# A change to a kernel

A Trainium2 kernel in raw Bass for eight cores. Each change is traced through the code before it is run; then its result is given, and at the end why.

## The inputs

From the reference program:

~~~python
D_MODEL = 1024
BATCH = 8
SEQ = 2048
DEPTH = 1
CHUNK = 128
A_GROUPS = 8
A_GROUP_DIM = D_MODEL // A_GROUPS
A_WIDTH = A_GROUPS * A_GROUP_DIM
B_HEADS = 16
B_HEAD_DIM = D_MODEL // B_HEADS
B_WIDTH = B_HEADS * B_HEAD_DIM
DILATED_PATTERNS = ((128, 1), (512, 4), (2048, 16))
N_BRANCHES = 2
D_FF = 4 * D_MODEL
EPS = 1e-6
IN_SPLITS = (A_WIDTH, 2 * A_WIDTH, 2 * A_WIDTH + B_WIDTH, 2 * A_WIDTH + 2 * B_WIDTH,
             2 * A_WIDTH + 3 * B_WIDTH, 2 * A_WIDTH + 3 * B_WIDTH + D_MODEL)
IN_COLS = 2 * A_WIDTH + 3 * B_WIDTH + N_BRANCHES * D_MODEL
kernel_name = "hybrid_gmlp_dilated_alibi_block"
def setup_inputs(seed: int = 0) -> dict:
    key = jax.random.key(seed)
    ks = jax.random.split(key, 20)
    f32 = jnp.float32
    def nrm(k, shape, scale):
        return jax.random.normal(k, shape, f32) * scale
    def gain(k, n):
        return 1.0 + nrm(k, (DEPTH, n), 0.02)
    return {
        "x": nrm(ks[0], (BATCH, SEQ, D_MODEL), 1.0),
        "norm_mix_pre": gain(ks[1], D_MODEL),
        "w_in": nrm(ks[2], (DEPTH, D_MODEL, IN_COLS), D_MODEL ** -0.5),
        "b_gate": nrm(ks[3], (DEPTH, N_BRANCHES, D_MODEL), 0.02),
        "ln_v_g": gain(ks[4], A_WIDTH),
        "ln_v_b": nrm(ks[5], (DEPTH, A_WIDTH), 0.02),
        "w_s": nrm(ks[6], (DEPTH, A_GROUPS, CHUNK, CHUNK), 0.5 * CHUNK ** -0.5),
        "b_s": 1.0 + nrm(ks[7], (DEPTH, A_GROUPS, CHUNK), 0.02),
        "w_a_proj": nrm(ks[8], (DEPTH, A_WIDTH, D_MODEL), A_WIDTH ** -0.5),
        "w_b_proj": nrm(ks[9], (DEPTH, B_WIDTH, D_MODEL), B_WIDTH ** -0.5),
        "w_out": nrm(ks[10], (DEPTH, D_MODEL, D_MODEL), D_MODEL ** -0.5),
        "norm_mix_post": gain(ks[11], D_MODEL),
        "norm_ffn_pre": gain(ks[12], D_MODEL),
        "w_ff1": nrm(ks[13], (DEPTH, D_MODEL, D_FF), D_MODEL ** -0.5),
        "w_ff2": nrm(ks[14], (DEPTH, D_FF, D_MODEL), D_FF ** -0.5),
        "norm_ffn_post": gain(ks[15], D_MODEL),
    }
~~~

## The kernel

This version passes the check below. Parts that the changes do not touch are left out, as marked.

~~~python
import math
from contextlib import ExitStack
import numpy as np
import ml_dtypes
import concourse.bass as bass
import concourse.mybir as mybir
from concourse.bass_utils import run_bass_kernel_spmd
F32 = mybir.dt.float32
BF16 = mybir.dt.bfloat16
AF = mybir.ActivationFunctionType
ALU = mybir.AluOpType
EPS = 1e-6
SEQ = 2048
DM = 1024
NCORES = 8
NHP = 8
K = 1024
class Stream:
    def __init__(self, e):
        self.e = e
        self.past = {}
    def wait_ge(self, sem, v):
        if v > self.past.get(id(sem), 0):
            self.e.wait_ge(sem, v)
            self.past[id(sem)] = v
FIRST = ("w6 g0 w16 t0 w4 t1 w4 t2 w4 t3 w6 k0 t4 q0 t5 w4 t6 v0 t7 v1 k1 t8 q1 t9 t10 v2 t11 v3 k2 t12 q2 t13 t14 v4 t15 v5 "
         "k3 q3 v6 v7").split()
# ... lines 28 to 34 stand in the diff
    PJ += [("v", _hp // 2 + 1, 4 * (_hp % 2) + _w) for _w in range(4)]
    for _w in range(4):
        PJ += [("k", _hp + 1, _w), ("q", _hp + 1, _w)]
for _w in range(4):
    PJ += [("k", 7, _w), ("q", 7, _w)]
NRAW = 7
PJ += [("r", n, hf) for n in range(NRAW) for hf in range(2)]
PJI = {t: i for i, t in enumerate(PJ)}
FBASE = [NFIRST + 12 * hp for hp in range(7)] + [NFIRST + 12 * 6 + 8]
# ... lines 44 to 50 stand in the diff
def fill_of(hp, k):
    a = FBASE[hp] + sum(FILL[hp][:k])
    return list(range(a, a + FILL[hp][k]))
def width(p, blocks):
    if p == 0:
        return 512 if blocks[1] < 15 else 384
    if p == 1:
        return 512 if blocks[1][1] < 3 else 384
    return 512
UORD = (0, 2, 1, 3, 4, 5, 6, 7)
UU = [(g, w) for g in UORD for w in range(4)]
UPE = ("u0 u1 u2 u3 a7 a8 u4 u5 u6 u7 u8 u9 u10 u11 a9 u12 a10 u13 B0 a11 u14 a12 u15 a13 a14 a15 u16 u17 u18 "
       "m0 m1 u19 m2 m3 u20 m4 m5 u21 m6 m7 u22 m8 m9 u23 m10 m11 u24 m12 m13 u25 m14 m15 u26 m16 m17 u27 m18 m19 u28 m20 m21 "
       "u29 m22 m23 u30 m24 m25 u31 m26 m27 p0.0 m28 m29 p0.1 m30 m31 p0.3").split()
UACT = ("u0 u1 a0 u2 a1 u3 a2 i0 a3 i1 a4 i2 u4 a5 u5 i3 u6 a6 u7 i4 u8 a7 u9 i5 u10 a8 u11 i6 a9 i7 u12 i8 a10 u13 i9 a11 i10 u14 a12 "
        "i11 u15 a13 i12 a14 i13 a15 i14 u16 u17 i15").split() + ["u%d" % k for k in range(18, 32)]
UDVE = ("S0 S1 W0 N0 S2 W1 N1 S3 N2 S4 N3 S5 N4 S6 N5 S7 N6 S8 N7 S9 N8 S10 N9 B0 S11 N10 X0 X1 S12 N11 X2 X3 S13 N12 X4 X5 S14 N13 X6 X7 "
        "S15 N14 N15").split()
UBANK = [(2, 3, 0, 1)[k % 4] for k in range(12)] + [0, 1, 0, 1] + [(4, 5, 0, 1, 2, 3)[k % 6] for k in range(16)]
def abank(n):
    return (6, 7) if n % 2 else (4, 5)
GPE = []
for _it in range(28):
    if _it == 0:
# ... lines 75 to 94 stand in the diff
    if i < 11:
        return ((4, 5), (0, 1), (6, 7))[(i - 4) % 3]
    return ((4, 5), (6, 7))[i % 2]
def tbank(i):
    return 3 if i <= 4 else 2 + i % 2
def rounds(g0):
    r = []
    for R in range(g0, 18):
        for g, j in ((R, 0), (R - 2, 5), (R - 1, 3), (R, 1), (R - 2, 6), (R - 1, 4), (R, 2)):
# ... lines 104 to 113 stand in the diff
def ring_slot(idx):
    return idx if idx < 4 else (0, 1, 2, 4, 3)[(idx - 4) % 5]
def ring_index(s, kind, n):
    return 30 * s + n if kind == 1 else 30 * s + 16 + n
def build_nc():
    nc = bass.Bass("TRN2", target_bir_lowering=False)
    def din(name, shape, dt=F32):
        return nc.dram_tensor(name, list(shape), dt, kind="ExternalInput").ap()
    x_d = din("x", [SEQ, DM])
    wqk_d = din("w_qk", [NHP, 128, 2048])
    wv_d = din("w_vb", [4, 128, 2048])
    wva_d = din("w_va", [4, 128, 2048])
    wu_d = din("w_u", [8, 128, 1024])
# ... lines 127 to 138 left out
    vscr_d = nc.dram_tensor("v_scr", [4, 4, 128, 4, 384], BF16).ap()
# ... lines 140 to 157 left out
    def ps(b):
        return psall[:, b, :]
# ... lines 160 to 180 left out
    wqk = [buf("wqk%d" % i, o * K, [8, 256]) for i, o in enumerate((144, 148, 60))]
# ... lines 182 to 198 left out
    wu = [buf("wu%d" % i, o * K, [8, 128]) for i, o in enumerate((132, 134, 140, 142, 128, 130, 136, 138))]
# ... lines 200 to 207 left out
    gv = [buf("gv%d" % i, o * K, [1024], F32) for i, o in enumerate((188, 192, 124))]
    hTc = [buf("hTc%d" % i, o * K, [8, 128]) for i, o in enumerate((64, 66, 68, 70, 92, 104, 160, 198, 200, 202))]
    tmpm = [buf("tmpm%d" % i, (204 + i) * K, [512]) for i in range(2)]
    raw = [buf("raw%d" % i, o * K, [1024], F32) for i, o in enumerate((112, 120, 128, 136, 88, 100, 72))]
# ... lines 212 to 218 left out
    xo = [buf("xo%d" % i, o * K, [1024], F32) for i, o in enumerate((176, 180, 144, 48, 52, 56, 60))]
    xslot = [0, 1, 2, 3, 4, 5, 6, 0, 1, 3, 4, 5, 6, 0, 1, 3]
    xn3 = [buf("xn3_%d" % i, o * K, [1024]) for i, o in enumerate((202, 44))]
# ... lines 222 to 224 left out
    junk5 = [buf("junk5%d" % i, o * K, [1024]) for i, o in enumerate((148, 36))]
    junk6 = [buf("junk6%d" % i, o * K, [1024]) for i, o in enumerate((150, 38))]
    tp = [buf("tp%d" % i, o * K, [1024], F32) for i, o in enumerate((40, 32))]
# ... lines 228 to 231 left out
    RO = [152, 160, 168, 192, 184]
    r1 = [buf("r1_%d" % i, o * K, [7, 4, 128]) for i, o in enumerate(RO)]
    r2 = [buf("r2_%d" % i, o * K, [8, 512]) for i, o in enumerate(RO)]
    sn = [buf("sn%d" % i, o * K, [512], F32) for i, o in enumerate((144, 146, 148, 150, 128, 130, 132, 134, 136, 138, 140, 142))]
# ... lines 236 to 239 left out
    XI = {}
# ... lines 241 to 245 left out
    XUSE = [(s, o, p) for s in range(2) for o in (5, 6) for p in range(4)]
    xi_nth = {u: sum(1 for v in XUSE[:i] if XI[v] == XI[u]) for i, u in enumerate(XUSE)}
# ... lines 248 to 260 left out
    d_x1, d_ra, d_rb = sems("d_x1", 7), sems("d_ra", 5), sems("d_rb", 5)
# ... lines 262 to 264 left out
    s_pj, s_pc, s_k0, s_k1, s_s, s_ex, s_mk, s_pt0, s_pt1, s_ln, s_rx, s_nm = [
        sem("s_" + n) for n in ("pj", "pc", "k0", "k1", "s", "ex", "mk", "pt0", "pt1", "ln", "rx", "nm")]
# ... lines 267 to 270 left out
    s_o, s_os, s_or, s_op, s_oa, s_oq, s_o2, s_on, s_ot, s_oc = [
        sem("s_" + n) for n in ("o", "os", "or", "op", "oa", "oq", "o2", "on", "ot", "oc")]
    s_f = sems("s_f", 7)
    s_sn1, s_sn2, s_sn3, s_re, s_e0, s_e1, s_e2, s_rl, s_hd, s_ts = [
        sem("s_" + n) for n in ("sn1", "sn2", "sn3", "re", "e0", "e1", "e2", "rl", "hd", "ts")]
    s_w2, s_sb, s_s1, s_ac, s_fs, s_ga, s_fr, s_fi = [sem("s_" + n) for n in ("w2", "sb", "s1", "ac", "fs", "ga", "fr", "fi")]
# ... lines 277 to 280 left out
    def conv_entry(i):
# ... lines 282 to 284 left out
        c = slice(2048 * h, 2048 * h + 2048)
        return w2b_d[q][:, c], w2_d[q][:, c]
    def tensor(e):
        s = Stream(e)
        def mm(out, l, r, start, stop):
            return e.matmul(out, lhsT=l, rhs=r, start=start, stop=stop, skip_group_check=True)
# ... lines 291 to 298 left out
        def transposes(bk, src):
            pbf = ps(bk).bitcast(BF16)
            for kc in range(8):
                t = e.transpose(out=pbf[:, 128 * kc:128 * kc + 128], in_=src[:, 128 * kc:128 * kc + 128], identity=ident[:])
            return t
        def project(G):
            kind, a, b = PJ[G]
            bk = (7, 6)[G % 2]
            s.wait_ge(s_gb, 2)
            s.wait_ge(s_pc, G - 1)
            if kind in "kq":
# ... lines 310 to 312 left out
                for kc in range(8):
                    m = mm(ps(bk), wqk_of(a)[:, kc, 128 * j:128 * j + 128], hT[:, kc, 512 * b:512 * b + 512], kc == 0, kc == 7)
            elif kind == "v":
                s.wait_ge(d_wv[a % 2], 16 * (a // 2 + 1))
                for u in range(2):
                    i = 2 * b + u
                    wait_tile(i)
                    for kc in range(8):
                        m = mm(ps(bk)[:, 256 * u:256 * u + 256], hT[:, kc, 128 * i:128 * i + 128], wvb[a % 2][:, kc, :], kc == 0 and u == 0, kc == 7)
            else:
                s.wait_ge(s_hc, a + 1)
                s.wait_ge(d_wva, 64)
                for kc in range(8):
                    m = mm(ps(bk), hTc[a][:, kc, :], wva[:, kc, 512 * b:512 * b + 512], kc == 0, kc == 7)
# ... lines 327 to 329 left out
        def scores(n):
# ... lines 331 to 338 left out
            for i, blk in enumerate(blocks):
                for hh in range(2):
                    rows = slice(64 * hh, 64 * hh + 64)
# ... lines 342 to 352 left out
                    t = mm(psall[:, sb + hh, n0:n0 + nn], kk, qq, i == 0, i == len(blocks) - 1)
            t.then_inc(s_s, 1)
        def pv(hp, c):
            idx, d, sd, hj = 4 * hp + c, hp % 2, (hp // 2) % 2, hp % 2
            s.wait_ge(s_nm, 2 * idx)
            s.wait_ge(d_v0[d], 64 * (hp // 2 + 1))
            s.wait_ge(d_v1[d], 16 * (hp // 2 + 1))
            def out(hh, m0, mn):
                return ps(4 + hh).rearrange("p (a m) -> p a m", a=4)[:, :, m0:m0 + mn]
            for j in range(8):
                s.wait_ge(s_mk, 20 * hp + j + 1)
                for i, blk in enumerate((2 * j, 2 * j + 1)):
                    w = 16 if blk < 15 else 8
                    for hh in range(2):
                        r = PT0[(8 * hp + j) % NP0][:, hh, 256 * i + 4 * w * c:256 * i + 4 * w * c + 4 * w]
                        m = mm(out(hh, 8 * blk, w), V0[d][:, blk, 64 * hh:64 * hh + 128], r.rearrange("p (a m) -> p a m", a=4),
                               blk == 0, False)
                if c == 3:
                    m.then_inc(s_pt0, 1)
            for n2 in range(2):
                s.wait_ge(s_mk, 20 * hp + 8 + 3 * c + n2 + 1)
                for i in range(2):
                    b = 2 * n2 + i
                    w = 64 if b < 3 else 32
                    for hh in range(2):
                        r = PT12[(3 * idx + n2) % NP12][:, hh, 256 * i:256 * i + 4 * w]
                        m = mm(out(hh, 32 * b, w), V1[d][:, 4 * c + b, 64 * hh:64 * hh + 128], r.rearrange("p (a m) -> p a m", a=4), False, False)
                m.then_inc(s_pt1, 1)
            s.wait_ge(s_mk, 20 * hp + 8 + 3 * c + 3)
            for a in range(4):
                for hh in range(2):
                    m = mm(ps(4 + hh)[:, 128 * a:128 * a + 128], stg[sd][:, 4 * c + a, hj, 64 * hh:64 * hh + 128],
                           PT12[(3 * idx + 2) % NP12][:, hh, 128 * a:128 * a + 128], False, a == 3)
            m.then_inc(s_pt1, 1)
        G = 0
        for t in FIRST:
            n = int(t[1:])
            if t[0] == "w":
                s.wait_ge(s_pi, 1)
                for _ in range(n):
                    mm(ps(2), warm[:, 0:128], warm[:], True, True)
            elif t[0] == "g":
                s.wait_ge(s_vi, 2)
                s.wait_ge(d_grow, 16)
                for hf in range(2):
                    mm(ps(6 + hf), ones1[0:1, :], grow[0:1, 512 * hf:512 * hf + 512], True, True).then_inc(s_gn, 1)
            elif t[0] == "t":
                s.wait_ge(d_c0, 32)
                s.wait_ge(s_xn, n + 1)
                if n >= 4:
                    wait_tile(n - 4)
                transposes((4, 5, 0, 1)[n % 4], xn[n % NXN]).then_inc(s_tr, 1)
            else:
                project(G)
                G += 1
        for hp in range(NHP):
            for k in range(10):
                scores(20 * hp + 2 * k)
                scores(20 * hp + 2 * k + 1)
                for G in fill_of(hp, k):
# ... lines 413 to 420 stand in the diff
        srcs = (hT, hT, yaT, ybT)
        rot = [(int(t[1:3]), int(t[4])) for t in GPE if t[0] == "p" and t[1:3] in ("28", "29", "30", "31")]
        def gate_done(it, j):
            s.wait_ge((s_th[0], s_th[1], s_m2, s_m3)[j], it + 1)
        def gate_product(it, j):
            cb, w = it // 4, it % 4
            if it < 28:
                bk = 4 * (it % 2) + j
                if it < 2:
                    used = [k for k in range(32) if UBANK[k] == bk]
                    if used:
                        s.wait_ge(s_ug, used[-1] + 1)
# ... lines 433 to 436 left out
            else:
                r = rot.index((it, j))
                bk = r % 3
                if r >= 3:
                    gate_done(*rot[r - 3])
                else:
                    gate_done(26, bk)
# ... lines 444 to 448 left out
            for kc in range(8):
                m = mm(ps(bk), wg[cb % 2][:, j, kc, :], srcs[j][:, kc, 512 * w:512 * w + 512], kc == 0, kc == 7)
            m.then_inc(s_gp[j], 1)
        for t in UPE:
            n = int(t[1:].split(".")[0])
            if t[0] == "p":
                gate_product(n, int(t[-1]))
            elif t[0] == "u":
                g, w = UU[n]
                bk = UBANK[n]
                before = [k for k in range(n) if UBANK[k] == bk]
                if before:
                    s.wait_ge(s_ug, before[-1] + 1)
                elif bk < 4:
# ... lines 463 to 465 left out
                if bk in (4, 5):
                    s.wait_ge(s_ge, 2 * 14 + 2)
                s.wait_ge(*((d_wu[g // 2], 32) if g < 4 else (d_wu[2], 64)))
                for kc in range(8):
                    m = mm(ps(bk), wu[g][:, kc, :], hT[:, kc, 512 * w:512 * w + 512], kc == 0, kc == 7)
                m.then_inc(s_u, 1)
            elif t[0] == "a":
# ... lines 473 to 478 left out
                for hf in range(2):
                    if n >= 9:
                        s.wait_ge(s_ge, 2 * (n - 2) + hf + 1)
                    for kc in range(8):
                        m = mm(ps(abank(n)[hf]), hc[:, kc, :], wva[:, kc, 512 * hf:512 * hf + 512], kc == 0, kc == 7)
                    m.then_inc(s_va, 1)
            elif t[0] == "B":
# ... lines 486 to 488 left out
                for hf in range(2):
                    mm(ps(2 + hf), onesf[:], wsTf[:, 512 * hf:512 * hf + 512], True, True).then_inc(s_gn, 1)
            else:
# ... lines 492 to 496 left out
                po = ps(6 + n % 2).rearrange("p (t b m) -> p t b m", t=16, b=4)
                for bi in range(4):
                    m = mm(po[:, :, bi, :], gc[:, (4 * n4 + bi + 6) % 16, 128 * g:128 * g + 128], wsT[:, g, :].rearrange("p (t m) -> p t m", t=16),
                           bi == 0, bi == 3)
                m.then_inc(s_gm, 1)
        def ffn1(n, j, ba, bb):
            h, g = n // 16, n % 16
            n1, n2 = slice(1024 * h, 1024 * h + 512), slice(1024 * h + 512, 1024 * h + 1024)
            idx = ring_index(h, 1, g)
            wt = r1[ring_slot(idx)]
            first = [i for i in range(idx + 1) if ring_slot(i) == ring_slot(idx)]
            s.wait_ge(d_ra[ring_slot(idx)], 16 * len(first))
            if j >= 2 and j != 5:
                s.wait_ge(d_rb[ring_slot(idx)], 16 * len([i for i in first if i % 30 < 16]))
            bk = (ba, bb, ba, bb, ba, ba, bb)[j]
# ... lines 512 to 525 left out
            for kc in range(4):
                r = (h2T[:, kc, n1], h2T[:, 4 + kc, n1], TB[:, 1, kc, :], TB[:, 0, kc, :], h2T[:, kc, n2], TB[:, 2, kc, :], h2T[:, 4 + kc, n2])[j]
                m = mm(ps(bk), wt[:, WSTEP[j], kc, :], r, j in (0, 1, 3) and kc == 0, kc == 3)
            m.then_inc(s_f[j], 1)
        def out_proj(i, q):
            hf = q // 2
            if q == 0:
# ... lines 533 to 535 left out
                bk = obank(i)
                before = [k for k in range(i) if obank(k) == bk]
                if before:
                    s.wait_ge(s_oa if before[-1] < NEARLY else s_op, before[-1] + 1)
                elif bk == (4, 5):
                    gate_done(27, 0)
                    gate_done(27, 1)
                elif bk == (6, 7):
# ... lines 544 to 548 left out
            for kc in range(4 * (q % 2), 4 * (q % 2) + 4):
                m = mm(ps(obank(i)[hf]), merged[:, kc, 128 * i:128 * i + 128], wout[:, kc, 512 * hf:512 * hf + 512], kc == 0, kc == 7)
# ... lines 551 to 563 left out
        for t in GPE:
            if t[0] == "p":
                gate_product(int(t[1:].split(".")[0]), int(t[-1]))
            elif t[0] == "o":
                i = int(t[1:].split(":")[0])
                for q in (int(t[-1]),) if ":" in t else range(4):
                    out_proj(i, q)
            elif t[0] == "t":
                out_transpose(int(t[1:]))
            else:
                n, j = int(t[1:].split(".")[0]), int(t[-1])
                if j < 2:
                    if n == 0:
                        s.wait_ge(s_op, 9)
                    else:
                        s.wait_ge(s_re if j == 0 else s_e2, n)
                ffn1(n, j, 0, 1)
        A = {"A11": lambda g, c: hid[:, g, 0, c], "A12": lambda g, c: hid[:, g, 1, c],
             "A22": lambda g, c: hid[:, g, 1, 512 + c.start:512 + c.stop],
# ... lines 583 to 593 stand in the diff
                        s.wait_ge(s_re if j == 0 else s_e2, n - 3)
                    elif h == 0:
                        if ba == 4:
                            s.wait_ge(s_op, 15)
                        elif ba == 6:
                            s.wait_ge(s_op, 16)
                        elif ba == 0:
                            s.wait_ge(s_re if j == 0 else s_e2, NMIX)
                        else:
# ... lines 603 to 639 stand in the diff
            return e.activation(out=out, in_=src, func=AF.Square, accum_out=acc)
        s.wait_ge(s_vi, 1)
        e.activation(out=stat[:, 63:64], in_=stat[:, 62:63], func=AF.Exp)
        for t in FIRST_ACT:
            n = int(t[1:])
            if t[0] == "s":
                s.wait_ge(d_x[n % NX], 16 * (n // NX + 1))
                s.wait_ge(s_sq, n)
                square(junk[:], xt[n % NX][:], stat[:, n:n + 1]).then_inc(s_sq, 1)
            else:
                s.wait_ge(s_tr, n + 1)
                e.activation(out=hT[:, :, 128 * n:128 * n + 128], in_=ps((4, 5, 0, 1)[n % 4]).bitcast(BF16).rearrange("p (k t) -> p k t", k=8),
                             func=AF.Copy).then_inc(s_hta, 1)
# ... lines 653 to 658 left out
            lo = 64 * hh
            s.wait_ge(s_pt1, 3 * idx + 3)
            s.wait_ge(s_nm, 2 * (idx - 2) + 2)
            e.activation(out=Lr[idx % 2][lo:lo + 64, :], in_=psr(4 + hh, 64 - lo, 128 - lo), func=AF.Ln).then_inc(s_ln, 1)
        def rexp(idx):
            s.wait_ge(s_ln, 2 * idx + 2)
            e.activation(out=Lr[idx % 2][:], in_=Lr[idx % 2][:], func=AF.Exp, scale=-1.0).then_inc(s_rx, 1)
        for hp in range(NHP):
            for k in range(10):
                n = 20 * hp + 2 * k
                exp(n)
                if k in (1, 2) and hp:
                    ln(4 * hp - 1, k - 1)
# ... lines 672 to 679 stand in the diff
        ln(31, 0)
        ln(31, 1)
        rexp(31)
        for t in UACT:
            n = int(t[1:])
            if t[0] == "u":
                g, w = UU[n]
                s.wait_ge(s_u, n + 1)
                e.activation(out=yaT[:, g, 512 * w:512 * w + 512], in_=ps(UBANK[n]), func=AF.Gelu_apprx_tanh).then_inc(s_ug, 1)
            elif t[0] == "a":
                s.wait_ge(s_gc, n - 2)
                for hf in range(2):
                    hs = slice(512 * hf, 512 * hf + 512)
                    if n < NRAW:
                        s.wait_ge(s_pc, PJI["r", n, hf] + 1)
                        src = raw[n][:, hs]
                    else:
                        s.wait_ge(s_va, 2 * (n - NRAW) + hf + 1)
                        src = ps(abank(n)[hf])
                    s.wait_ge(s_rx, 32)
                    e.activation(out=gv[n % 3][:, hs], in_=src, func=AF.Gelu_apprx_tanh).then_inc(s_ge, 1)
# ... lines 701 to 704 left out
        def tanh(it, j):
# ... lines 706 to 708 left out
            bk = 4 * (it % 2) + j
            if it >= 28:
                bk = [t for t in GPE if t[0] == "p" and t[1:3] in ("28", "29", "30", "31")].index("p%d.%d" % (it, j)) % 3
            e.activation(out=sg[it % 2][j][:], in_=ps(bk), func=AF.Tanh, scale=0.5,
                         bias=small[:, bg_c + 8 * j + cb:bg_c + 8 * j + cb + 1]).then_inc(s_th[j], 1)
        def snap(dst, bk, sig):
            e.activation(out=dst[:], in_=ps(bk), func=AF.Copy).then_inc(sig, 1)
        def ffn1(n, j, bk):
            h, g = n // 16, n % 16
            s.wait_ge(s_f[j], n + 1)
            if j == 5:
                e.activation(out=hid[:, g, 1, 0:512], in_=ps(bk), func=AF.Relu).then_inc(s_re, 1)
                return
            k = {0: 0, 2: 1, 4: 2}[j]
            users = (s_e0, s_e2, s_e1)
            if n < NMIX:
# ... lines 725 to 728 left out
            else:
                dst = snap_buf(h, g, k)
                if h == 0 and g == NMIX:
                    s.wait_ge(d_x1[2], 16)
                    s.wait_ge(s_on, 3)
                if (h == 0 and g >= NMIX + 4) or (h == 1 and g >= 4):
# ... lines 735 to 738 left out
            snap(dst, bk, (s_sn1, s_sn2, s_sn3)[k])
        def snap_buf(h, g, k):
            return sn[(3 * (g - NMIX) + k) % 12] if h == 0 else sn[(3 * g + k + 8) % 12]
        def square_sum(h, o, p):
            q = 16 * h + 4 * (1, 4, 5, 6).index(o) + p
            s.wait_ge(s_fs, q)
            if o == 5:
                s.wait_ge(s_w2, f2count(h, o, 1, p))
                src = ps(p)
            else:
                s.wait_ge(s_ac, 12 * h + {1: 0, 4: 4, 6: 8}[o] + p + 1)
                src = sn[{1: 0, 4: 8, 6: 4}[o] + p][:]
            col = {1: 8, 4: 13, 5: 12, 6: 9}[o]
            square(junk4[:], src, st[p][:, col:col + 1]).then_inc(s_fs, 1)
        for it in range(30):
            tanh(it, 0)
            tanh(it, 1)
        for t in OACT:
            if t[0] == "h":
                tanh(int(t[1:3]), int(t[-1]))
            elif t[0] in "1234":
                ffn1(int(t[2:]), {"1": 0, "2": 2, "3": 4, "4": 5}[t[0]], 0)
            else:
# ... lines 762 to 772 stand in the diff
                if h == 1 and q == 0:
                    square_sum(0, 6, 3)
            for o in range(7):
                for p in range(4):
                    if o in (0, 3, 4):
                        s.wait_ge(s_w2, f2count(h, o, 1, p))
                        if o == 0:
                            s.wait_ge(s_e2, 16 * h + 16)
                        snap(sn[{0: 0, 3: 4, 4: 8}[o] + p], p, s_sb)
                    elif o in (1, 5) or (o == 6 and (h == 1 or p < 3)):
                        square_sum(h, o, p)
                if o == 4:
                    for p in range(4):
                        square_sum(h, 4, p)
    def out_act(s, e, square, kind, i):
# ... lines 788 to 800 left out
        else:
            s.wait_ge(s_ot, i + 1)
            e.activation(out=h2T[:, :, 128 * i:128 * i + 128], in_=ps(tbank(i)).bitcast(BF16).rearrange("p (k t) -> p k t", k=8),
                         func=AF.Copy).then_inc(s_oc, 1)
    def vector(e):
# ... lines 806 to 814 left out
        for hf in range(2):
            s.wait_ge(s_gn, hf + 1)
            e.tensor_copy(out=gbc[:, 512 * hf:512 * hf + 512], in_=ps(6 + hf)).then_inc(s_gb, 1)
# ... lines 818 to 820 left out
        def copy_proj(G):
            kind, a, b = PJ[G]
            src = ps((7, 6)[G % 2])
            s.wait_ge(s_pj, G + 1)
            if kind == "k":
                e.tensor_copy(out=KT[a % 2][:, 512 * b:512 * b + 512], in_=src).then_inc(s_pc, 1)
            elif kind == "q":
                e.tensor_copy(out=QT[a % 2][:, 512 * b:512 * b + 512], in_=src).then_inc(s_pc, 1)
            elif kind == "v":
                o = stg[a % 2][:, 2 * b:2 * b + 2, :, :].rearrange("p t h (s c) -> p (t h) s c", s=3)[:, :, 0:3:2, :]
                e.tensor_copy(out=o, in_=src.rearrange("p (a s c) -> p a s c", a=4, s=2)).then_inc(s_pc, 1)
            else:
                e.tensor_copy(out=raw[a][:, 512 * b:512 * b + 512], in_=src).then_inc(s_pc, 1)
        def copy_k0(hp, w):
            s.wait_ge(s_pc, PJI["k", hp, w] + 1)
            o0 = KT0[hp % 2][:].rearrange("p (b t m a) -> p t a b m", b=16, t=4, a=4)[:, w]
            k = KT[hp % 2][:, 512 * w:512 * w + 512].rearrange("p (a m) -> p a m", a=4)
            e.tensor_copy(out=o0, in_=k.rearrange("p a (b m) -> p a b m", b=16)).then_inc(s_k0, 1)
        G = 0
        for t in FIRST_DVE:
# ... lines 841 to 847 left out
            elif t[0] == "c":
                s.wait_ge(s_tr, n + 1)
                e.tensor_copy(out=hT[:, :, 128 * n:128 * n + 128],
                              in_=ps((4, 5, 0, 1)[n % 4]).bitcast(BF16).rearrange("p (k t) -> p k t", k=8)).then_inc(s_htd, 1)
# ... lines 852 to 856 left out
        def mask(n):
# ... lines 858 to 877 left out
            else:
                o0 = 256 * p
                a, w = (16, 8) if p == 0 else (4, 32)
                f = lambda t: t[:, :, 256:384].rearrange("p h (a q) -> p h a q", a=a)
                tt(pt[:, :, 0:256], et[:, :, 0:256], eb[:, :, o0:o0 + 256], ALU.mult)
                tt(f(pt), f(et), eb[:, :, o0:o0 + 256].rearrange("p h (a q) -> p h a q", a=a)[:, :, :, 0:w], ALU.mult).then_inc(s_mk, 1)
        def norms(idx):
            hp, c = idx // 4, idx % 4
            s.wait_ge(s_rx, idx + 1)
            for hh in range(2):
                lo = 64 * hh
                tt(ybT[lo:lo + 64, hp, 512 * c:512 * c + 512], psr(4 + hh, lo, lo + 64), Lr[idx % 2][lo:lo + 64, :], ALU.mult).then_inc(s_nm, 1)
        def copy(G):
            copy_proj(G)
            if PJ[G][0] == "k":
                copy_k0(PJ[G][1], PJ[G][2])
        left = []
        for hp in range(NHP):
            for k in range(10):
                n = 20 * hp + 2 * k
                F = fill_of(hp, k)
                for G in left:
                    copy(G)
                left = []
                if k == 0 and hp:
# ... lines 903 to 910 stand in the diff
                        copy(G)
                elif len(F) == 2:
                    copy(F[0])
                    left = F[1:]
                else:
                    left = F
                mask(n + 1)
        norms(30)
        for G in left + list(range(len(PJ) - 2, len(PJ))):
            copy(G)
        norms(31)
        def stats(n):
# ... lines 923 to 929 left out
        for t in UDVE:
# ... lines 931 to 945 left out
            elif t[0] == "B":
                s.wait_ge(d_bs, 16)
                for g in range(8):
                    s.wait_ge(s_gn, 2 + g // 4 + 1)
                    c = slice(128 * g, 128 * g + 128)
                    stt(BS[:, c], ps(2 + g // 4)[:, 128 * (g % 4):128 * (g % 4) + 128], small[:, lb_c + g:lb_c + g + 1], BS[:, c], ALU.mult,
# ... lines 952 to 960 left out
        for m0 in range(0, 32, 2):
            for m in (m0, m0 + 1):
# ... lines 963 to 966 left out
                stt(tmpm[m % 2][:], ps(6 + m % 2), small[:, lg_c + g:lg_c + g + 1], Rx[:, g, :], ALU.mult, ALU.add).then_inc(s_gt, 1)
# ... lines 968 to 973 left out
        rot = [(int(t[1:3]), int(t[4])) for t in GPE if t[0] == "p" and t[1:3] in ("28", "29", "30", "31")]
        def merge(it):
            cb, w = it // 4, it % 4
            bk = [4 * (it % 2) + j if it < 28 else rot.index((it, j)) % 3 for j in range(4)]
# ... lines 978 to 980 left out
            stt(g[1][:], g[1][:], 1.0, ps(bk[3]), ALU.add, ALU.mult).then_inc(s_m3, 1)
# ... lines 982 to 984 left out
            stt(m[:], g[0][:], 1.0, ps(bk[2]), ALU.add, ALU.mult).then_inc(s_m2, 1)
# ... lines 986 to 1003 left out
        def ffn1(n, k, bk):
            h, g = n // 16, n % 16
            if n < NMIX:
                a = [sne[(3 * g + j) % 8] for j in range(3)]
            elif h == 0:
                a = [sn[(3 * (g - NMIX) + j) % 12] for j in range(3)]
            else:
                a = [sn[(3 * g + j + 8) % 12] for j in range(3)]
            if k == 0:
# ... lines 1013 to 1021 left out
                tt(hid[:, g, 0, 0:512], ps(bk), a[0][:], ALU.add).then_inc(s_e0, 1)
            elif k == 1:
                s.wait_ge(s_f[3], n + 1)
                s.wait_ge(s_sn3, n + 1)
                tt(hid[:, g, 1, 512:1024], ps(bk), a[2][:], ALU.add).then_inc(s_e1, 1)
# ... lines 1027 to 1029 left out
            elif k == 2:
                s.wait_ge(s_f[6], n + 1)
                s.wait_ge(s_sn2, n + 1)
                tt(hid[:, g, 0, 512:1024], ps(bk), a[1][:], ALU.add).then_inc(s_e2, 1)
            else:
                s.wait_ge(s_e0, n + 1)
                s.wait_ge(s_e2, n + 1)
                e.tensor_scalar(out=hid[:, g, 0, :], in0=hid[:, g, 0, :], scalar1=0.0, scalar2=0.0, op0=ALU.max, op1=ALU.max).then_inc(s_rl, 1)
                s.wait_ge(s_re, n + 1)
                s.wait_ge(s_rl, 2 * n + 1)
                tt(hid[:, g, 1, :], hid[:, g, 1, :], hid[:, g, 1, :], ALU.mult).then_inc(s_hd, 1)
                s.wait_ge(s_rl, 2 * n + 2)
                tt(hid[:, g, 0, :], hid[:, g, 0, :], hid[:, g, 0, :], ALU.mult).then_inc(s_hd, 1)
        def token_sums(h, k):
            n1, n2 = slice(1024 * h, 1024 * h + 512), slice(1024 * h + 512, 1024 * h + 1024)
# ... lines 1045 to 1061 left out
        def out_row(kind, i):
            u, x_ = st[i % 4], xo[xslot[i]]
            b0 = obank(i)[0]
            pp = psall[:, b0:b0 + 2, :].rearrange("p b c -> p (b c)")
            if kind == "p":
                s.wait_ge(s_or, 2 * i + 2)
                s.wait_ge(d_gain, 32)
                if i < NEARLY:
                    m = stt(pp, pp, u[:, 4:5], gpost[:], ALU.mult, ALU.mult)
                else:
                    s.wait_ge(s_oa, i - 1)
                    if i == NEARLY:
                        s.wait_ge(s_gp[3], 32)
                    m = stt(tp[i % 2][:], pp, u[:, 4:5], gpost[:], ALU.mult, ALU.mult)
                m.then_inc(s_op, 1)
            elif kind == "a":
                s.wait_ge(s_op, i + 1)
                s.wait_ge(d_x[xslot[i]], 32 + 16 * xslot[:i + 1].count(xslot[i]))
                tt(x_[:], pp if i < NEARLY else tp[i % 2][:], x_[:], ALU.add).then_inc(s_oa, 1)
            else:
                s.wait_ge(s_o2, 2 * i + 2)
                s.wait_ge(d_gain, 32)
                s.wait_ge(s_oa, i + 1)
                b = 0 if i < NEARLY else i % 2
                before = [k for k in range(i) if (0 if k < NEARLY else k % 2) == b]
                if before:
                    s.wait_ge(s_ot, before[-1] + 1)
                stt(xn3[b][:], x_[:], u[:, 7:8], gpre[:], ALU.mult, ALU.mult).then_inc(s_on, 1)
# ... lines 1090 to 1093 left out
        for t in ODVE:
# ... lines 1095 to 1102 left out
            else:
                out_row(t[0], int(t[1:]))
        def acc(h, o, p):
            q = (1, 4, 6).index(o)
            d = sn[(0, 8, 4)[q] + p]
            s.wait_ge(s_w2, f2count(h, o, 1, p))
            s.wait_ge(s_sb, 12 * h + (0, 8, 4)[q] + p + 1)
            tt(d[:], ps(4 + p), d[:], ALU.add).then_inc(s_ac, 1)
        def gained(h, o, p):
            q = (1, 4, 5, 6).index(o)
            hf = 1 if o in (4, 6) else 0
            src = ps(p) if o == 5 else sn[(0, 8, 0, 4)[q] + p][:]
            s.wait_ge(s_fs, 16 * h + 4 * q + p + 1)
            s.wait_ge(s_vi, 8)
            tt(src, src, gfin[:, 512 * hf:512 * hf + 512], ALU.mult).then_inc(s_ga, 1)
        def fin(h, o, p):
            u = (h, o, p)
            c0 = 12 if o == 5 else 8
            s.wait_ge(s_fr, 16 * h + 8 * (o == 6) + 2 * p + 2)
            s.wait_ge(s_ga, 16 * h + 4 * (o - 3) + p + 1)
            s.wait_ge(d_xi[XI[u]], 16 * xi_nth[u] + 16)
            for hf in range(2):
                src = (ps(p), sn[8 + p][:])[hf] if o == 5 else (sn[p][:], sn[4 + p][:])[hf]
                x_ = xi_half(u, hf)
                stt(x_, src, st[p][:, c0 + 3:c0 + 4], x_, ALU.mult, ALU.add).then_inc(s_fi, 1)
        def end_half(h):
            fin(h, 6, 2)
            gained(h, 6, 3)
# ... lines 1131 to 1137 stand in the diff
                if q == 0:
                    s.wait_ge(s_hd, 32 * h + 8 * g4 + 8)
                    if h:
                        s.wait_ge(s_w2, 40)
                    tt(S1[:, gs, :], hid[:, gs, 0, 512:1024], hid[:, gs, 1, 512:1024], ALU.add).then_inc(s_s1, 1)
                else:
                    s.wait_ge(s_s1, w0 + 2 * g4 + 1)
                    tt(hid[:, gs, 0, 512:1024], hid[:, gs, 0, 0:512], hid[:, gs, 0, 512:1024], ALU.subtract).then_inc(s_s1, 1)
            for q, (g, j) in enumerate(rounds(g0)):
                n, bb = 16 * h + g, pairs[(g - g0) % 4][1]
                if j == 1:
                    ffn1(n, 0, bb)
                elif j == 6:
                    ffn1(n, 2, bb)
                    ffn1(n, 3, bb)
                elif j == 4:
                    ffn1(n, 1, bb)
# ... lines 1155 to 1160 stand in the diff
                    e.tensor_scalar(out=gfin[:], in0=gfin[:], scalar1=math.sqrt(DM), scalar2=0.0, op0=ALU.mult, op1=ALU.add).then_inc(s_vi, 1)
                if h == 1 and (g, j) == (0, 1):
                    end_half(0)
            s1_sum(0, 3)
            s1_sum(1, 3)
            for p in range(4):
                acc(h, 1, p)
                if p:
                    gained(h, 1, p - 1)
            gained(h, 1, 3)
            for hh in range(2):
                for p in range(4):
                    gs, c = slice(8 * hh, 8 * hh + 8), slice(128 * p, 128 * p + 128)
                    q = w0 + 8 + 2 * (4 * hh + p)
                    s.wait_ge(s_w2, f2count(h, 2, hh, p))
                    tt(S1[:, gs, c], S1[:, gs, c], hid[:, gs, 0, c], ALU.subtract).then_inc(s_s1, 1)
                    s.wait_ge(s_s1, q + 1)
                    s.wait_ge(s_w2, f2count(h, 1, hh, p))
                    tt(hid[:, gs, 1, c], hid[:, gs, 1, c], S1[:, gs, c], ALU.subtract).then_inc(s_s1, 1)
# ... lines 1180 to 1200 left out
    def gpsimd(e):
        s = Stream(e)
        def rstd(src, mid, dst, sc, eps, half, sig, count):
            e.tensor_scalar(out=mid, in0=src, scalar1=sc, scalar2=eps, op0=ALU.mult, op1=ALU.add).then_inc(sig, 1)
            s.wait_ge(sig, count)
            e.tensor_tensor(out=dst, in0=mid, in1=half, op=ALU.pow).then_inc(sig, 1)
        def load(out, src, sig):
            e.dma_start(out=out, in_=src).then_inc(sig, 16)
# ... lines 1209 to 1214 left out
        def convert(i):
            out, src = conv_entry(i)
            s.wait_ge(d_cv[i % 2], 16 * (i // 2))
            e.dma_start(out=out, in_=src).then_inc(d_cv[i % 2], 16)
# ... lines 1219 to 1246 left out
        for hp in range(NHP):
# ... lines 1248 to 1335 left out
        for t in OACT:
# ... lines 1337 to 1368 left out
    def sync(e):
        s = Stream(e)
        def load(out, src, sig):
            e.dma_start(out=out, in_=src).then_inc(sig, 16)
# ... lines 1373 to 1379 left out
        def load_v(hp):
            d, pr = hp % 2, hp // 2
            s.wait_ge(d_vs, 64 * (pr + 1))
            src = vscr_d[pr].rearrange("c m a x -> (c m a) x")[:, 192 * d:192 * d + 192]
            s0 = src.rearrange("(c b q) x -> c q b x", c=4, q=32)
            for c in range(4):
                load(V0[d][32 * c:32 * c + 32, :, :], s0[c], d_v0[d])
            load(V1[d][:], src.rearrange("(b p) x -> p b x", p=128), d_v1[d])
# ... lines 1388 to 1406 left out
        for hp in range(NHP):
# ... lines 1408 to 1463 left out
            else:
                stored(22)
            load(xo[j][:], toks(x_d, i), d_x[j])
        def store_x1(i):
            s.wait_ge(s_oa, i + 1)
            e.dma_start(out=x1_d[i], in_=xo[xslot[i]][:]).then_inc(d_x1[xslot[i]], 16)
        def ring_wait(idx):
            slot = ring_slot(idx)
            before = [i for i in range(idx) if ring_slot(i) == slot]
            if before:
                b = before[-1]
                h, r = b // 30, b % 30
                if r < 16:
                    s.wait_ge(s_f[6], 16 * h + r + 1)
                else:
                    s.wait_ge(s_w2, f2count(h, (r - 16) // 2, (r - 16) % 2, 3))
            elif slot == 0:
                s.wait_ge(s_gp[2], 32)
            elif slot in (1, 2):
                stored(29 + slot)
            elif slot == 3:
                s.wait_ge(s_mg, 32)
            else:
                s.wait_ge(s_op, 16)
                s.wait_ge(s_on, 16)
        def load_w1(h, g):
            idx = ring_index(h, 1, g)
            ring_wait(idx)
            stored(g)
            wt = r1[ring_slot(idx)]
            load(wt[:, 0:3].rearrange("p q k c -> p (q k c)"), w1b_d[g][:, 512:2048], d_ra[ring_slot(idx)])
            load(wt[:, 3:7].rearrange("p q k c -> p (q k c)"), w1c_d[g], d_rb[ring_slot(idx)])
        def load_w2(h, o, hh):
            idx = ring_index(h, 2, 2 * o + hh)
            ring_wait(idx)
            src, q = PROD[o][1:3]
            if src == "c":
                for g in range(8 * hh, 8 * hh + 8):
                    stored(16 + g)
            load(r2[ring_slot(idx)][:].rearrange("p g c -> p (g c)"), (w2b_d if src == "b" else w2c_d)[q][:, 4096 * hh:4096 * hh + 4096],
                 d_ra[ring_slot(idx)])
# ... lines 1505 to 1592 left out
        for b in range(8):
            last = [u for u in XUSE if XI[u] == b][-1]
            s.wait_ge(d_xi[b], 16 * xi_nth[last] + 48)
# ... lines 1596 to 1678 left out
~~~

## The check

Each version is built for the chip and then run in the instruction-level simulator with its race detector on. The run must end, and the outputs must be finite and agree with the reference within bounds. A version can fail by a data race, a semaphore race, a deadlock, NaN or inf, wrong values, a read of memory that it has not written, or a refusal by the build. The simulator fills memory that was never written with NaN and refuses most reads of bytes that still belong to an earlier tile.

## Change 1, to the kernel above

~~~diff
--- before.py
+++ after.py
@@ -28,7 +28,7 @@
 FIRST_ACT = "s0 s1 s2 c0 s3 s4 c2 s5 s6 s7 s8 c4 s9 s10 c6 s11 s12 s13 c8 s14 s15 c10 c12 c14".split()
 FIRST_DVE = ("x0 x1 x2 c1 x3 x4 c3 x5 x6 k0 x7 K0 q0 c5 x8 x9 v0 c7 v1 x10 x11 k1 x12 q1 c9 x13 v2 c11 x14 v3 x15 k2 c13 K1 q2 "
              "K2 v4 c15 v5 k3 K3 q3 v6 v7").split()
-FILL = [[2, 1, 2, 1, 2, 0, 2, 0, 2, 0]] * 6 + [[1, 1, 1, 1, 1, 0, 2, 0, 1, 0]] + [[2, 1, 2, 1, 2, 0, 2, 0, 2, 0]]
+FILL = [[2, 1, 2, 1, 2, 1, 1, 0, 2, 0]] + [[2, 1, 2, 1, 2, 0, 2, 0, 2, 0]] * 5 + [[1, 1, 1, 1, 1, 0, 2, 0, 1, 0]] + [[2, 1, 2, 1, 2, 0, 2, 0, 2, 0]]
 PJ = [(t[0], 0, int(t[1:])) for t in FIRST if t[0] in "kqv"]
 NFIRST = len(PJ)
 for _hp in range(6):
@@ -44,7 +44,8 @@
 JOBS = [(0, (2 * j, 2 * j + 1)) for j in range(8)]
 for _c in range(4):
     JOBS += [(1, ((_c, 0), (_c, 1))), (1, ((_c, 2), (_c, 3))), (2, tuple(4 * _c + a for a in range(4)))]
-PVSLOT = {5: 0, 7: 1, 9: 2}
+PVSLOT = [{6: 0, 7: 1, 9: 2}] + [{5: 0, 7: 1, 9: 2}] * 7
+NMSLOT = [{7: 0, 8: 1}] + [{6: 0, 8: 1}] * 7
 NP0, NP12 = 9, 6
 NCV = [3, 3, 2, 3, 3, 3, 3, 0]
 CVN = [sum(NCV[:i]) for i in range(9)]
@@ -75,20 +76,20 @@
         GPE += ["p1.0", "p1.1", "p0.2", "p1.3", "p1.2"]
     elif _it > 1:
         GPE += ["p%d.%d" % (_it, j) for j in (0, 1, 3, 2)]
-GPE += ("p28.0 p28.1 p28.3 p28.2 p29.0 p29.1 o0 p29.3 p29.2 o1 p30.0 p30.1 p30.3 p30.2 o2 t0 p31.0 p31.1 p31.3 p31.2 o3 t1 "
-        "o4 o5 t2 o6 t3 o7 t4 o8 t5 o9 t6 o10 t7").split()
+GPE += ("p28.0 p28.1 p28.3 p28.2 p29.0 p29.1 o0 p29.3 p29.2 o1 p30.0 p30.1 p30.3 p30.2 o2 p31.0 p31.1 t0 p31.3 p31.2 o3 "
+        "o4 t1 o5 t2 o6 t3 o7 t4 o8 t5 o9 t6 o10 t7").split()
 OACT = ("s0 q0 s1 h30.0 h30.1 q1 s2 c0 h31.0 h31.1 q2 s3 c1 s4 q3 s5 q4 c2 s6 q5 c3 s7 q6 c4 s8 q7 c5 s9 q8 c6 s10 q9 c7").split()
 ODVE = ("p0 a0 b29 p1 m30 a1 n0 b30 p2 m31 a2 n1 b31 p3 a3 n2 p4 a4 n3 p5 a5 n4 p6 a6 n5 p7 a7 n6 p8 a8 n7 p9 a9 n8 T0 T1 e0.0 p10 a10 "
         "n9 T2 T3 n10 e1.0").split()
 NMIX = 5
-GPE += "f0.0 f0.1 t8 o11:0 o11:1 f0.2 f0.3 t9 o11:2 f0.4 o11:3 t10 f0.5 f0.6".split()
-OACT += "1.0 c8 q10 2.0 c9 3.0 s11 c10 4.0".split()
+GPE += "f0.0 f0.1 t8 o11:0 o11:1 o11:2 f0.2 f0.3 t9 o11:3 f0.4 f0.5 f0.6 t10".split()
+OACT += "1.0 c8 q10 2.0 c9 s11 3.0 4.0 c10".split()
 for _k in range(1, NMIX):
     GPE += ("f%d.0 f%d.1 o%d:0 o%d:1 f%d.2 f%d.3 o%d:2 f%d.4 o%d:3 t%d f%d.5 f%d.6"
             % (_k, _k, 11 + _k, 11 + _k, _k, _k, 11 + _k, _k, 11 + _k, 10 + _k, _k, _k)).split()
     OACT += ["1.%d" % _k, "q%d" % (10 + _k), "2.%d" % _k, "3.%d" % _k, "s%d" % (11 + _k), "4.%d" % _k, "c%d" % (10 + _k)]
     ODVE += ["e2.%d" % (_k - 1), "p%d" % (10 + _k), "a%d" % (10 + _k), "e0.%d" % _k, "e3.%d" % (_k - 1), "n%d" % (10 + _k), "e1.%d" % _k]
-ODVE += ["e2.4", "p15", "a15", "e3.4"]
+ODVE += ["e2.4", "e3.4"]
 def obank(i):
     if i < 4:
         return ((4, 5), (6, 7))[i % 2]
@@ -104,10 +105,14 @@
             if g0 <= g < 16:
                 r.append((g, j))
     return r
+def pairs_of(h):
+    return ((4, 5), (0, 1), (6, 7), (2, 3)) if h == 0 else ((0, 1), (2, 3), (4, 5), (6, 7))
 WSTEP = (0, 1, 4, 3, 5, 2, 6)
 PROD = (("A11", "b", 1, 0, True), ("A12", "b", 2, 4, True), ("S", "c", 0, 4, True), ("S", "c", 1, 0, False), ("S3", "c", 2, 0, False),
         ("A22", "c", 3, 0, False), ("A12", "b", 3, 4, False))
 def prod_order(s, o):
+    if (s, o) == (0, 0):
+        return [(h, p) for h in range(2) for p in (2, 3, 0, 1)]
     return [(h, p) for h in range(2) for p in range(4)] if o < 5 + (s == 0) else [(h, p) for p in range(4) for h in range(2)]
 def f2count(s, o, h, p):
     return 56 * s + 8 * o + prod_order(s, o).index((h, p)) + 1
@@ -413,8 +418,8 @@
                     project(G)
                 if k == 0 and hp:
                     pv(hp - 1, 3)
-                if k in PVSLOT:
-                    pv(hp, PVSLOT[k])
+                if k in PVSLOT[hp]:
+                    pv(hp, PVSLOT[hp][k])
         for G in range(len(PJ) - 2, len(PJ)):
             project(G)
         pv(7, 3)
@@ -583,11 +588,41 @@
              "S3": lambda g, c: hid[:, g, 0, 512 + c.start:512 + c.stop], "S": lambda g, c: S1[:, g, c]}
         for h in range(2):
             g0 = NMIX if h == 0 else 0
-            pairs = ((4, 5), (6, 7), (0, 1), (2, 3)) if h == 0 else ((0, 1), (2, 3), (4, 5), (6, 7))
+            pairs = pairs_of(h)
+            def second(o, hh, p):
+                nm, src, q, bank0, start = PROD[o]
+                idx = ring_index(h, 2, 2 * o + hh)
+                slot = ring_slot(idx)
+                s.wait_ge(d_ra[slot], 16 * len([i for i in range(idx + 1) if ring_slot(i) == slot]))
+                bk = bank0 + p
+                if o == 0:
+                    s.wait_ge(s_hd, 32 * h + 16 * hh + 16)
+                    if hh == 0:
+                        last = [g for g in range(g0, 16) if pairs[(g - g0) % 4][0] == p // 2 * 2][-1]
+                        s.wait_ge(s_e2 if p % 2 else s_re, 16 * h + last + 1)
+                elif o == 1:
+                    s.wait_ge(s_hd, 32 * h + 32)
+                elif o == 2:
+                    s.wait_ge(s_s1, 24 * h + 8)
+                    s.wait_ge(s_ac, 12 * h + p + 1)
+                elif o == 3:
+                    s.wait_ge(s_sb, 12 * h + p + 1)
+                    s.wait_ge(s_s1, 24 * h + 8 + 2 * (4 * hh + p) + 1)
+                elif o == 4:
+                    s.wait_ge(s_sb, 12 * h + 4 + p + 1)
+                elif o == 5:
+                    s.wait_ge(s_sb, 12 * h + 8 + p + 1)
+                elif o == 6:
+                    s.wait_ge(s_s1, 24 * h + 8 + 2 * (4 * hh + p) + 2)
+                    s.wait_ge(s_ac, 12 * h + 4 + p + 1)
+                for g in range(8):
+                    m = mm(ps(bk), A[nm](8 * hh + g, slice(128 * p, 128 * p + 128)), (r2[slot])[:, g, :],
+                           start and hh == 0 and g == 0, hh == 1 and g == 7)
+                m.then_inc(s_w2, 1)
             for q, (g, j) in enumerate(rounds(g0)):
                 n = 16 * h + g
                 ba, bb = pairs[(g - g0) % 4]
-                if h == 0 and q == 7:
+                if h == 0 and q == 10:
                     out_transpose(15)
                 if j < 2:
                     if g - g0 >= 4:
@@ -603,37 +638,12 @@
                             s.wait_ge(s_oc, 16)
                     else:
                         s.wait_ge(*{0: (s_fi, 4), 2: (s_fi, 8), 4: (s_ac, 10), 6: (s_ac, 12)}[ba])
+                if (g, j) == (15, 5):
+                    second(0, *prod_order(h, 0)[0])
                 ffn1(n, j, ba, bb)
-            for o, (nm, src, q, bank0, start) in enumerate(PROD):
-                for hh, p in prod_order(h, o):
-                    idx = ring_index(h, 2, 2 * o + hh)
-                    slot = ring_slot(idx)
-                    s.wait_ge(d_ra[slot], 16 * len([i for i in range(idx + 1) if ring_slot(i) == slot]))
-                    bk = bank0 + p
-                    if o == 0:
-                        s.wait_ge(s_hd, 32 * h + 16 * hh + 16)
-                        if hh == 0:
-                            last = [g for g in range(g0, 16) if pairs[(g - g0) % 4][0] == p // 2 * 2][-1]
-                            s.wait_ge(s_e2 if p % 2 else s_re, 16 * h + last + 1)
-                    elif o == 1:
-                        s.wait_ge(s_hd, 32 * h + 32)
-                    elif o == 2:
-                        s.wait_ge(s_s1, 24 * h + 8)
-                        s.wait_ge(s_ac, 12 * h + p + 1)
-                    elif o == 3:
-                        s.wait_ge(s_sb, 12 * h + p + 1)
-                        s.wait_ge(s_s1, 24 * h + 8 + 2 * (4 * hh + p) + 1)
-                    elif o == 4:
-                        s.wait_ge(s_sb, 12 * h + 4 + p + 1)
-                    elif o == 5:
-                        s.wait_ge(s_sb, 12 * h + 8 + p + 1)
-                    elif o == 6:
-                        s.wait_ge(s_s1, 24 * h + 8 + 2 * (4 * hh + p) + 2)
-                        s.wait_ge(s_ac, 12 * h + 4 + p + 1)
-                    for g in range(8):
-                        m = mm(ps(bk), A[nm](8 * hh + g, slice(128 * p, 128 * p + 128)), (r2[slot])[:, g, :],
-                               start and hh == 0 and g == 0, hh == 1 and g == 7)
-                    m.then_inc(s_w2, 1)
+            for o in range(7):
+                for hh, p in prod_order(h, o)[1 if o == 0 else 0:]:
+                    second(o, hh, p)
     def scalar(e):
         s = Stream(e)
         def square(out, src, acc):
@@ -672,8 +682,8 @@
                 exp(n + 1)
                 if k == 2 and hp:
                     rexp(4 * hp - 1)
-                if k in PVSLOT:
-                    idx = 4 * hp + PVSLOT[k]
+                if k in PVSLOT[hp]:
+                    idx = 4 * hp + PVSLOT[hp][k]
                     ln(idx, 0)
                     ln(idx, 1)
                     rexp(idx)
@@ -762,11 +772,11 @@
                 out_act(s, e, square, t[0], int(t[1:]))
         for h in range(2):
             g0 = NMIX if h == 0 else 0
-            pairs = ((4, 5), (6, 7), (0, 1), (2, 3)) if h == 0 else ((0, 1), (2, 3), (4, 5), (6, 7))
+            pairs = pairs_of(h)
             for q, (g, j) in enumerate(rounds(g0)):
-                if h == 0 and q == 2:
+                if h == 0 and q == 4:
                     out_act(s, e, square, "q", 15)
-                if h == 0 and q == 8:
+                if h == 0 and q == 11:
                     out_act(s, e, square, "c", 15)
                 if j in (0, 2, 4, 5):
                     ffn1(16 * h + g, j, pairs[(g - g0) % 4][0])
@@ -903,8 +913,8 @@
                     norms(4 * hp - 2)
                 elif k == 4 and hp:
                     norms(4 * hp - 1)
-                elif k in (6, 8):
-                    norms(4 * hp + k // 2 - 3)
+                elif k in NMSLOT[hp]:
+                    norms(4 * hp + NMSLOT[hp][k])
                 mask(n)
                 if k == 0:
                     for G in F:
@@ -1131,7 +1141,7 @@
             fin(h, 6, 3)
         for h in range(2):
             g0 = NMIX if h == 0 else 0
-            pairs = ((4, 5), (6, 7), (0, 1), (2, 3)) if h == 0 else ((0, 1), (2, 3), (4, 5), (6, 7))
+            pairs = pairs_of(h)
             w0 = 24 * h
             def s1_sum(q, g4):
                 gs = slice(4 * g4, 4 * g4 + 4)
@@ -1155,6 +1165,9 @@
                     if g > 4 and g % 4 in (1, 2):
                         s1_sum(g % 4 - 1, g // 4 - 1)
                 if h == 0 and (g, j) == (NMIX, 1):
+                    out_row("p", 15)
+                    out_row("a", 15)
+                if h == 0 and (g, j) == (NMIX + 1, 1):
                     out_row("n", 15)
                 if h == 0 and (g, j) == (NMIX + 1, 6):
                     s.wait_ge(d_gfin, 16)
~~~

### Trace

1. Hunks in the diff's order.
- `FILL[0]` moves one projection from slot k=6 to k=5.
- `PVSLOT` becomes per head pair, with pair 0 at {6:0, 7:1, 9:2}. `NMSLOT` is new, with pair 0 at {7:0, 8:1}.
- `GPE`: t0 moves after p31.1, t1 after o4, o11:2 before f0.2, t10 after f0.6.
- `OACT`: s11 goes before 3.0, c10 after 4.0. `ODVE` loses p15 and a15.
- `pairs_of(0)` swaps pairs (6,7) and (0,1).
- `prod_order(0, 0)` becomes p in (2,3,0,1) for each hh, and this also changes `f2count`.
- Tensor: pv uses the new slots. The product body becomes `second`, the first product is hoisted before (15,5), and t15 moves to q 10.
- Scalar: new PV slots, q15 at q 4, c15 at q 11.
- Vector: norms by `NMSLOT`; p15 and a15 at (5,1), n15 at (6,1).

2. `FILL[0]` is 2+1+2+1+2+1+1+0+2+0 = 12, the old sum, so `FBASE` holds. Does a one-entry slot break the copies? On vector a length-1 F takes `left = F` and is copied at the start of the next k. The k=6 project waits `s_pc` G-1, which the copies up to k=5 supply. The count works out.

3. Head pair 0 attention. pv(0,0) at k=6 needs `s_mk` 11, reached by mask(10) in k=5. Scalar runs ln(0) and rexp(0) at k=6, and norms(0) stands at k=7 before mask(14). pv(0,1) at tensor k=7 waits `s_nm` 2 from norms(0) and `s_mk` 14 from mask(13) in k=6. pv(0,2) at k=9 waits `s_nm` 4 from norms(1) at k=8 and `s_mk` 17 from mask(16). mask(14) reuses the PT12 slots of idx 0, whose reader pv(0,0) is issued in k=6. There is no cycle. For hp 1 to 7 the dictionaries equal the old ones, and the k==4 branch still comes first.

4. The t0 move. c0 in ACT stands before h31.0, and t0 now follows p31.0 and p31.1. Is that a cycle? p31.0 is rot index 12 and waits on rot[9] = (30,1), whose tanh precedes c0. p31.1 waits on rot[10] = (30,3), set by m30. n0 follows m30 on vector and precedes m31. All of these come without c0. t1 after o4 needs n1, and o4 on banks (4,5) needs row 2's p or a, both ahead of n1.

5. The f0 step. s11 needs o11:3, which tensor now issues before f0.4, so s11 ahead of 3.0 is consistent. t10 after f0.6 needs n10, which precedes e1.0 on vector; f0.6 follows e1.0. c10 is then last. Bank 2 passes from t8 to t10 through c8.

6. Tail of row 15. rounds(5) begins (5,0) (5,1) (5,2) (6,0) (5,3) (6,1) (5,4) (6,2) (7,0) (5,5) (6,3) (7,1). p15 follows e0 of g=5. (7,0), now on banks (6,7), waits `s_op` 16, and (6,0) on banks (0,1) waits `s_re` 5, already reached. q15 on ACT follows the (6,0) snap and needs a15 from vector's (5,1). n15 at (6,1) precedes t15 at q 10. (8,0) on banks (2,3) needs `s_oc` 16 from c15 at ACT q 11. On the printed streams no cycle exists. The sync order of store_x1(15) against the load of g=5 is left out, so that relation stays unverified.

7. q15 now follows the snap to sn[3] at 150K, and junk6[0] also starts at 150K. Does q15 write that buffer? The line choosing the index is left out, so nothing is concluded.

8. Hoisted product. For h=0 the first entry is (hh 0, p 2): bank 2, `s_hd` 16, and last g with pair (2,3) = 12, so `s_re` 13. Group g=15 uses (15-5)%4 = 2, the pair (6,7), so banks do not clash. The p=0 product takes last g = 14 and `s_re` 15. For h=1 the first is (0,0) on bank 0 with last g = 12; g=15 is again on (6,7). These waits suit the new bank order.

9. Who else depends on product order? Scalar's o==0 snaps and vector's `acc` use `f2count` per (hh, p), which follows the change. For o=0 the counts of hh=1 become p2: 5, p3: 6, p0: 7, p1: 8, and those consumers want exactly their own bank's product.

10. Sync uses it differently: `s.wait_ge(s_w2, f2count(h, (r - 16) // 2, (r - 16) % 2, 3))`. This takes p=3 as the last reader of a weight slot. Does that hold for (s, o) = (0, 0)? The order within hh is now 2, 3, 0, 1, so p=3 is second and p=0 and p=1 still read the slot.

11. Numbers. ring_index(0,2,0) = 16, and ring_slot(16) takes (16-4)%5 = 2, giving slot 2. idx 21 takes (21-4)%5 = 2, slot 2 too; it is load_w2 for o=2, hh=1. Its `before[-1]` is 16, h=0, r=16, so the wait is f2count(0,0,0,3) = 2. It was 4 under the old order. Tensor still has second(0,0,0) and second(0,0,1), counts 3 and 4, whose matmuls read `(r2[slot])[:, g, :]` in slot 2.

12. Could another wait in load_w2 hold it back? `src` is "c" for o=2, so `stored(16 + g)` waits appear, but they concern the stores into `w2c_d`. The preceding idx 20 sits in slot 1 with predecessor 15, and waits `s_f[6]` 16. That increment comes from (15,6), issued before the rest of o=0. Tensor issues (0,3), count 2, and then (0,0) and (0,1) with nothing tying the DMA to them. The printed path gives the load no order after either.

13. A second case: idx 17 goes to (17-4)%5 = 3, slot 4, and idx 22 returns to slot 4. The wait is f2count(0,0,1,3) = 6, with (1,0) and (1,1), counts 7 and 8, still to read. For s=1, `prod_order` keeps p=3 last within each hh, and for o from 1 to 4 likewise, so the fault is confined to the new branch.

14. What the hazard is. The DMA into r2[2] writes SBUF while TensorE streams its moving operand from it. The Trainium skill states that engines run independently and that unsynchronised access to the same memory is a real hazard, so issue position alone orders nothing. In `ring_wait` the order after these reads is left to the `s_w2` count, and 2 admits the load too early.

15. Weighing. Attention slots, gate rotation and the row 15 tail close on printed lines; the unseen sync order leaves a small chance of an earlier stop. The ring wait fails to order the refill of slot 2, and later of slot 4, after the p=0 and p=1 products of the first half's o=0. The forecast is a data race on r2 between the load for idx 21 and second(0,0,0) or second(0,0,1).

Verdict before the run: it fails with a data race (chance of passing: 5 in 100).

### Result

The version failed with a data race.

~~~text
RaceCondition: Single-core race (core 0)
WRITE(sb_r2_2_197) without proper synchronization with prior op READ(sb_r2_2_197) which is PE instruction #6025, but this WRITE is only synchronized with PE instructions through #6016. The current op is SDMA packets on HWDGE queue of SP (qSPDynamicHW) engines 0,1,2,3,4,5,6,7,8,9,10,11,12,13,14,15 (#226 on engine 0).
Prior Instruction I-7227 :  PE Matmult out=[dt.float32@pst_set+512:[[4096, 128], [1, 512]]] in=[dt.bfloat16@sb_r2_2_197_set:[[4096, 128], [1, 512]], dt.bfloat16@sb_hid_186_set+128:[[32768, 128], [1, 128]]] start_tensor_calc=True stop_tensor_calc=False tile_size=(128, 128) tile_position=(0, 0) 
Current Instruction I-14493 :  SP DMACopy out=[dt.bfloat16@sb_r2_2_197_set:[[4096, 128], [1, 4096]]] in=[dt.bfloat16@w2_comb_set+4096:[[8192, 128], [1, 4096]]] queue=qSPDynamicHW mode=Copy oob_is_err=True cce_op=AluOpType.bypass single_packet=False ant_dge_precooked=True  update:S[d_ra2]+=16
~~~

## Trying a fix

Steps 10, 11 and 13 found this. `w2_comb_set+4096` into `sb_r2_2_197` is idx 21; PE #6016 closes count 2, and #6025, bank 1 with start, opens second(0, 0, 1), count 4. `ring_wait` must take the largest count over p, curing slot 4 too.

~~~diff
--- before.py
+++ after.py
@@ -1490,5 +1490,5 @@
                     s.wait_ge(s_f[6], 16 * h + r + 1)
                 else:
-                    s.wait_ge(s_w2, f2count(h, (r - 16) // 2, (r - 16) % 2, 3))
+                    s.wait_ge(s_w2, max(f2count(h, (r - 16) // 2, (r - 16) % 2, p) for p in range(4)))
             elif slot == 0:
                 s.wait_ge(s_gp[2], 32)
~~~

The load for idx 21 now waits for count 4 and idx 22 for count 8, so all four readers of each slot are counted. For every other product p=3 already gives the maximum, so those waits stay. Both totals come from products whose own weights, idx 16 and 17, are loaded earlier, so no cycle arises. The run already got past the row 15 tail; a later fault in left-out waits on product order is the remaining risk. Chance of passing: 92 in 100.

The patched version passed the check.

In the simulator the run shows no further fault behind the race; the patched version was not run on a chip. The patch cures the fault: the refills of slots 2 and 4 now follow all four readers. It keeps every part of the change and gives up the too-early start of those two loads. Slot 4 was never reported, and the same line mends it, so no other printed place needs mending.

## Why change 1 failed

The deciding rule comes from the code and the message: the refill of a ring slot must wait for the slot's last read. Before the change p ran 0 to 3, so the fixed p=3 in `ring_wait` named that last read. The Trainium skill has a DMA's semaphore wait done by the issuing sequencer and engines otherwise unordered, so a chip could overwrite weights still being streamed. How often was not measured.

The trace in hindsight. Steps 10 and 11 decided it, and the message names the slot, the load and one of the two readers forecast.

Step 13's second case recounts, but the failing run stopped before showing it; the patched version waits for 8 there.

Steps 6 and 7 rested on left-out lines: the sync order of `store_x1`, and the index of `junk6`. The repair did not alter those lines, and the passing run closes both doubts for the simulator only.

To carry over. When a change permutes the order in which products are issued, check every wait that names one fixed index as the last reader of a shared buffer, and recompute its count under the new order.
